# A change to a kernel

A Trainium2 kernel in raw Bass. Each change is traced through the code before it is run; then its result is given, and at the end why.

## The inputs

From the reference program:

~~~python
D_MODEL = 1024
BATCH = 1
SEQ = 256
DEPTH = 2
N_MIXERS = 2
SB_HEADS = 16
SB_HEAD_DIM = D_MODEL // SB_HEADS
Q_BLOCK = 128
RET_HEADS = 8
RET_QK_DIM = D_MODEL // RET_HEADS
RET_V_DIM = 2 * RET_QK_DIM
RET_CHUNK = 128
ROPE_BASE = 10000.0
N_EXPERTS = 16
N_GROUPS = 4
EXPERTS_PER_GROUP = N_EXPERTS // N_GROUPS
TOP_K = 2
D_EXPERT = D_MODEL // 2
N_SB = (DEPTH + 1) // 2
N_RET = DEPTH // 2
DEEPNORM_ALPHA = (2 * DEPTH) ** 0.25
DEEPNORM_BETA = (8 * DEPTH) ** -0.25
LN_EPS = 1e-5
DEPTH_2 = 1
SSM_WIDTH = D_MODEL // 2
SSM_GROUP = 16
SSM_GROUPS = SSM_WIDTH // SSM_GROUP
SSM_STATE = 64
DT_MIN = 1e-3
DT_MAX = 1e-1
ATTN_HEADS = 8
ATTN_KV_HEADS = 2
HEAD_DIM = 64
ATTN_WIDTH = ATTN_HEADS * HEAD_DIM
IDX_HEADS = 8
IDX_DIM = 32
TOPK_MAX = 256
ROPE_THETA = 10000.0
NEG_BIG = -1e30
PEER_HEADS = 8
PEER_KEYS = 128
PEER_EXPERTS = PEER_KEYS * PEER_KEYS
PEER_KEY_DIM = 128
PEER_TOPK = 16
PEER_CHUNK = 128
NORM_EPS = 1e-6
IN_WIDTH = sum(IN_SPLITS)
_drawn_inputs = setup_inputs
def setup_inputs(seed=0):
    out = dict(first_inputs(seed))
    for name, value in second_inputs(seed + 1).items():
        if name != "x":
            out[name + "_2"] = value
    return out
def setup_inputs(seed=0):
    import zlib
    import numpy as np
    out = dict(_drawn_inputs(seed))
    spreads = {}
    factors = {'ret_gn_g': 2.8,
     'a_re_2': 200.0,
     'norm_f_g_2': 22.945,
     'a_im_2': 30.376,
     'log_dt_2': 30.824,
     'b_re_2': 37.92,
     'b_im_2': 37.152,
     'c_re_2': 35.232,
     'c_im_2': 38.168}
    for name, (base, spread) in spreads.items():
        noise = np.random.default_rng([zlib.crc32(name.encode()), seed]).standard_normal(out[name].shape)
        drawn = base * np.exp(spread * noise) if base else spread * noise
        out[name] = __import__('jax').numpy.asarray(drawn.astype(out[name].dtype))
    for name, factor in factors.items():
        out[name] = (out[name] * factor).astype(out[name].dtype)
    return out
~~~

## The kernel

This version passes the check below. Parts that the changes do not touch are left out, as marked.

~~~python
from contextlib import ExitStack
import concourse.bass as bass
import numpy as np
from concourse import mybir
from concourse.alu_op_type import AluOpType as ALU
F32 = mybir.dt.float32
BF16 = mybir.dt.bfloat16
I32 = mybir.dt.int32
F32R = mybir.dt.float32r
U32 = mybir.dt.uint32
ACT = mybir.ActivationFunctionType
AX = mybir.AxisListType
P = 128
T = 256
# ... lines 15 to 24 left out
SB_HEADS = 16
SB_DIM = D // SB_HEADS
# ... lines 27 to 44 left out
MODS = 3 * KD
SPLIT_K = 2 * KD
FIRST_MODS = [(0, p) for p in range(MODS)] + [(1, p) for p in range(MODS)] + [(2, p) for p in range(SPLIT_K)]
LATER_MODS = [(2, p) for p in range(SPLIT_K, MODS)] + [(3, p) for p in range(MODS)]
# ... lines 49 to 53 left out
class Core:
    def __init__(self, nc, ctx, inputs):
# ... lines 56 to 59 left out
        self.bank = ctx.enter_context(nc.psum_tensor("bank", [P, 8, 512], F32))
        self.consts = self.sb("consts", [P, 7, P])
        self.ident = self.consts[:, 0, :]
        self.tri_neg = self.consts[:, 1, :]
        self.ones_neg = self.consts[:, 2, :]
# ... lines 65 to 75 left out
    def sb(self, name, shape, dt=F32):
        return self.ctx.enter_context(self.nc.sbuf_tensor(name, shape, dt))
# ... lines 78 to 96 left out
def fetch_chunks(sp, K, upto):
    upto = min(upto, CHUNKS)
    for n in range(K.fetched, upto):
        if n >= RING:
            sp.wait_ge(K.chunk_used, n - RING + 1)
        size = SHORT.get(n, CHUNK)
        sp.dma_start(K.ring[:, n % RING, 0:size], K.A["stream"][n, :, 0:size]).then_inc(K.landed[n % RING], 16)
    K.fetched = max(K.fetched, upto)
def wait_chunk(pe, K, n):
    pe.wait_ge(K.landed[n % RING], 16 * (n // RING + 1))
def feature_product(pe, K, n, xT, bank0, slot=None, land=None):
# ... lines 108 to 116 left out
def token_product(pe, K, n, xT, banks, cols=COLS, kt=KD, start=True, stop=True):
# ... lines 118 to 126 left out
    def __init__(self, K, scope, name, n0, x=None, x_done=False):
        split = lambda n, shape: scope.enter_context(K.nc.sbuf_tensor(f"{name}_{n}", [P] + shape, F32R))
        self.K, self.n0 = K, n0
# ... lines 130 to 205 left out
def first_buffers(K, scope):
    sb = lambda n, shape, dt=F32: scope.enter_context(K.nc.sbuf_tensor(n, shape, dt))
    K.hT = sb("hT", [P, KD, T])
    K.mod = sb("mod", [P, 3 * D])
    K.ring = sb("ring", [P, RING, CHUNK])
    K.c_row = sb("c_row", [P, D])
    K.mods, K.mod_bias = sb("mods", [P, 4, MODS]), sb("mod_bias", [P, 4, MODS])
    K.ln_cols, K.cols = sb("ln_cols", [P, 2, 4, KD]), sb("cols", [P, 2, KD])
    K.router, K.router_b = sb("router", [P, KD, EXPERTS]), sb("router_b", [P, EXPERTS])
def split_buffers(K, scope):
    K.halves = scope.enter_context(K.nc.sbuf_tensor("halves", [P, 2, KD * T], F32R))
    K.x_hi, K.x_lo = (K.halves[:, i, :].rearrange("p (k t) -> p k t", k=KD) for i in range(2))
class Modulations:
    def __init__(self, K, scope, name, blocks, slots):
        self.K, self.blocks, self.slots = K, blocks, slots
        self.ring = scope.enter_context(K.nc.sbuf_tensor(f"{name}_mod_ring", [P, slots, D], F32))
        self.junk = K.mod[:, D:2 * D].bitcast(BF16).rearrange("p (b k) -> p b k", b=2)
        self.landed = [K.sem(f"{name}_mod_in{i}") for i in range(slots)]
        self.used = K.sem(f"{name}_mod_used")
    def fetch(self, sp, first, last):
        for b in range(first, last):
            if b >= self.slots:
                sp.wait_ge(self.used, b - self.slots + 1)
            row, p = self.blocks[b]
            sp.dma_start(self.ring[:, b % self.slots, :], self.K.A["ada_t"][row, p]).then_inc(self.landed[b % self.slots], 16)
    def fold(self, dve, first, last):
        c_wide = self.K.bank[:, 6:8, :].rearrange("p b c -> p (b c)")
        for b in range(first, last):
            row, p = self.blocks[b]
            dve.wait_ge(self.landed[b % self.slots], 16 * (b // self.slots + 1))
            if b >= 2:
                dve.wait_ge(self.used, b - 1)
            dve.tensor_tensor_reduce(out=self.junk[:, b % 2, :], in0=self.ring[:, b % self.slots, :], in1=c_wide, scale=1.0, scalar=0.0,
                                     op0=ALU.mult, op1=ALU.add, accum_out=self.K.mods[:, row, p:p + 1]).then_inc(self.used, 1)
def norm_columns(dve, c, K, norm, row):
    c.do(dve.tensor_tensor(K.mods[:, row, 0:SPLIT_K], K.mods[:, row, 0:SPLIT_K], K.mod_bias[:, row, 0:SPLIT_K], ALU.add))
    shift, scale = (K.mods[:, row, i:SPLIT_K:2] for i in range(2))
# ... lines 243 to 245 left out
class GateRow:
    def __init__(self, K, name, row, banks):
        self.K, self.row, self.banks = K, row, banks
        self.column, self.diagonal, self.made, self.taken = (
            K.sem(f"{name}_gate_{s}") for s in ("column", "diagonal", "made", "taken"))
        self.diag = K.mod[:, 0:D].rearrange("p (k f) -> p k f", k=KD)
    def vector(self, dve):
        gate = self.K.mods[:, self.row, SPLIT_K:MODS]
        dve.tensor_tensor(gate, gate, self.K.mod_bias[:, self.row, SPLIT_K:MODS], ALU.add).then_inc(self.column, 1)
    def scalar_diagonal(self, act, ks=range(KD)):
        act.wait_ge(self.column, 1)
        for k in ks:
            gate = self.K.mods[:, self.row, SPLIT_K + k:SPLIT_K + k + 1]
            act.activation(self.diag[:, k, :], self.K.ident, ACT.Copy, scale=gate).then_inc(self.diagonal, 1)
    def tensor(self, pe):
        pe.wait_ge(self.diagonal, KD)
        for i in range(2):
            pe.matmul(self.K.bank[:, self.banks + i, :], self.K.ones_neg, self.diag[:, 4 * i:4 * i + 4, :], start=True,
# ... lines 264 to 291 left out
    def __init__(self, K, scope, name, s, split=False, last=False, by_half=False):
        self.K, self.s, self.split, self.last, self.by_half = K, s, split, last, by_half
# ... lines 294 to 311 left out
        K, mine = self.K, slice(tt * P, (tt + 1) * P)
# ... lines 313 to 327 left out
        K, c, s, cols = self.K, self.c, self.s, slice(half * 512, (half + 1) * 512)
# ... lines 329 to 336 left out
        K, c, s = self.K, self.c, self.s
# ... lines 338 to 344 left out
        K, c, mine = self.K, self.c, slice(tt * P, (tt + 1) * P)
# ... lines 346 to 358 left out
def stick_breaking_stage(K):
    nc = K.nc
    n0 = START["sb_in"]
    W = T + P
    act_done, dve_done, q_zeroed, zeroed = (K.sem(f"sb_{s}") for s in ("act_done", "dve_done", "q_zeroed", "v_zeroed"))
    with ExitStack() as stage:
        sb = lambda n, s: stage.enter_context(nc.sbuf_tensor(f"sb_{n}", s, F32))
        oT = sb("oT", [P, KD, T])
        mods = Modulations(K, stage, "sb", FIRST_MODS, 6)
        heads = stage.enter_context(ExitStack())
        sb = lambda n, s: heads.enter_context(nc.sbuf_tensor(f"sb_{n}", s, F32))
        qz = sb("qz", [P, SB_HEADS, T])
        kT = sb("kT", [P, KD, T])
# ... lines 372 to 378 stand in the diff
            c_in, small_in, c_wide, turned, cols_ready, h_raw, h_made, x_high, x_low, bias_ready, chain = (
                K.sem(f"ada_{s}") for s in ("c_in", "small_in", "c_wide", "turned", "cols", "h_raw", "h", "x_high", "x_low",
                                            "bias", "dve"))
            @block.sync
            def _(sp):
                sp.dma_start(K.c_row[:], K.A["c_row"].to_broadcast([P, D])).then_inc(c_in, 16)
                sp.dma_start(K.mod_bias[:], K.A["ada_b"]).then_inc(small_in, 16)
                fetch_chunks(sp, K, n0 + 1)
                mods.fetch(sp, 0, FIRST)
                fetch_chunks(sp, K, n0 + RING)
# ... lines 389 to 395 stand in the diff
                pool.memset(vz[:], 0.0).then_inc(zeroed, 1)
                products.low(pool, n0, True)
                for k in range(KD):
                    pool.wait_ge(x_high, k + 1)
                    pool.tensor_tensor(K.x_lo[:, k, :], K.hT[:, k, :], K.x_hi[:, k, :].bitcast(F32), ALU.subtract).then_inc(x_low, 1)
                for j in range(1, 6):
                    products.low(pool, n0 + j, j < 4)
            @block.tensor
            def _(pe):
                pe.wait_ge(K.loaded, 32)
                for k in range(KD):
                    for tt in range(TT):
# ... lines 408 to 421 left out
                    if j < 4:
                        products.feature_product(pe, n0 + j, b)
                    else:
                        products.token_product(pe, n0 + j, [K.bank[:, b + tt, :] for tt in range(TT)])
            def empty(eng, i, done):
                def scaled(out, src, scale):
                    if i == 0:
                        return eng.activation(out, src, ACT.Copy, scale=scale)
                    return eng.tensor_scalar(out, src, scale, None, ALU.mult)
                eng.wait_ge(q_zeroed, 1)
                for j in range(6):
                    if i == 0 and j < 5:
# ... lines 434 to 440 stand in the diff
                        "p (c t) -> p c t", c=2)
                    eng.wait_ge(K.chunk_used, n0 + j + 1)
                    if 2 <= j < 4:
                        c = 4 * (j - 2) + 2 * i
                        scaled(kT[:, c:c + 2, :], src.rearrange("p (c t) -> p c t", c=2), 1.0).then_inc(done, 1)
                        continue
                    for half in range(2):
                        lo = half * SB_DIM
                        if j < 2:
                            head = 8 * j + 4 * i + half
                            last = scaled(qz[lo:lo + SB_DIM, head:head + 3:2, :],
                                          pair[lo:lo + SB_DIM, :, :], SB_DIM ** -0.5)
# ... lines 453 to 458 left out
            def _(act):
# ... lines 460 to 470 left out
                                   ACT.Copy).then_inc(h_raw, 1)
                products.high(act, n0, True)
                act.wait_ge(bias_ready, 1)
                for k in range(KD):
                    act.wait_ge(mods.used, 2 * k + 2)
                    for i in range(2):
                        one = K.mods[:, 0, 2 * k + i:2 * k + i + 1]
                        act.activation(one, one, ACT.Identity, bias=K.mod_bias[:, 0, 2 * k + i:2 * k + i + 1]).then_inc(cols_ready, 1)
                    act.wait_ge(cols_ready, 2 * k + 2)
                    act.wait_ge(h_raw, 4)
                    act.activation(K.hT[:, k, :], K.hT[:, k, :], ACT.Identity,
                                   bias=K.mods[:, 0, 2 * k:2 * k + 1], scale=K.mods[:, 0, 2 * k + 1:2 * k + 2]).then_inc(h_made, 1)
# ... lines 483 to 488 stand in the diff
                dve.wait_ge(small_in, 16)
                c.step(dve.tensor_scalar(K.mod_bias[:, :, 1:SPLIT_K:2], K.mod_bias[:, :, 1:SPLIT_K:2], 1.0, None, ALU.add))
                c.do(dve.tensor_scalar(K.mod_bias[:, :, SPLIT_K:MODS], K.mod_bias[:, :, SPLIT_K:MODS], 1.0, None, ALU.add))
                dve.sem_inc(bias_ready, 1)
                dve.wait_ge(c_wide, 1)
                mods.fold(dve, 0, FIRST)
                empty(dve, 1, dve_done)
        z_made, z_abs, soft, sp_made, sp_masked, s_made, a_made, a_masked, o_made, o_done = (
            K.sem(f"sb_{s}") for s in ("z_made", "z_abs", "soft", "sp_made", "sp_masked", "s_made", "a_made",
                                       "a_masked", "o_made", "o_done"))
        act_chain = K.sem("sb_act")
# ... lines 500 to 536 stand in the diff
                        if h % 2 == 0 and pair >= 2:
                            pe.wait_ge(o_done, pair - 1)
                        pe.wait_ge(a_masked, h + 1)
                        parts = [(out, vz[:, 0, h, :], a[:, 0:T]), (out[:, P:T], vz[:, 1, h, :], a[:, T:W])]
                        for n, (o, v, prob) in enumerate(parts if h % 2 == 0 else parts[::-1]):
                            last = pe.matmul(o, v, prob, start=(h % 2 == 0 and n == 0), stop=(h % 2 == 1 and n == 1),
                                             skip_group_check=True)
# ... lines 544 to 551 stand in the diff
                        if h >= NB:
# ... lines 553 to 567 stand in the diff
                        act.wait_ge(z_abs, i + 1)
                        if i >= NB:
                            act.wait_ge(sp_made, i - NB + 1)
# ... lines 571 to 593 stand in the diff
        with ExitStack() as scope, nc.Block() as block:
            s = scope.enter_context(nc.sbuf_tensor("sb_norm_s", [P, TT, D], F32))
            norm = LayerNorm(K, scope, "sb", s)
            gate = GateRow(K, "sb", 0, 4)
            chain = K.sem("sb_out_dve")
            @block.sync
            def _(sp):
                mods.fetch(sp, REST + mods.slots, len(FIRST_MODS))
                fetch_chunks(sp, K, next_start("sb_out") + RING)
            @block.tensor
            def _(pe):
                def product(tt, dh):
                    wait_chunk(pe, K, n_out + dh)
# ... lines 607 to 624 left out
                router_logits(pe, K, norm, 1)
            @block.scalar
            def _(act):
                gate.scalar_diagonal(act)
                gate.scalar_take(act)
                for tt in range(TT):
                    norm.scalar_std(act, tt)
                    norm.scalar_take(act, tt)
            @block.vector
            def _(dve):
                c = Chain(dve, chain)
                dve.wait_ge(mods.used, REST)
                dve.wait_ge(K.small_loaded, 48)
# ... lines 638 to 651 stand in the diff
                norm.vector_var(dve, 1)
                norm.vector_norm(dve, 1)
                norm.vector_take(dve, 1)
def moe_stage(K, layer):
    nc = K.nc
    name = f"moe{layer}"
    n0, n_end = START[name], next_start(name)
    s_ = lambda s: K.sem(f"{name}_{s}")
    exp_ready, exp_made, group_ready, ranks_made, weights_ready, flag_ready = (
        s_(s) for s in ("exp_ready", "exp_made", "group", "ranks", "weights", "flag"))
    silu_done, prod_done, hidden_done, chain, spread, copied = (
        s_(s) for s in ("silu", "prod", "hidden", "dve", "spread", "copied"))
    with ExitStack() as stage:
# ... lines 665 to 1022 left out
        def tensor_dense(pe):
# ... lines 1024 to 1040 left out
            for n in range(EXPERTS // 2):
                if n >= 4:
                    pe.wait_ge(copied, n - 3)
                pe.matmul(K.bank[:, n % 4, :], K.ones_neg, diag[:, 2 * n:2 * n + 2, :], start=True,
# ... lines 1045 to 1116 left out
        with nc.Block() as block:
# ... lines 1118 to 1144 left out
            def _(pe):
# ... lines 1146 to 1152 left out
                pe.matmul(K.bank[:, 1, 0:GROUPS], K.tri_neg, group[:, 0, :], start=True, stop=False)
                pe.matmul(K.bank[:, 1, 0:GROUPS], K.ones_neg, group[:, 1, :], start=False, stop=True)
                pe.matmul(K.bank[:, 2, 0:GROUPS], K.tri_neg, group[:, 1, :], start=True, stop=True)
                pe.matmul(K.bank[:, 3, 0:GROUPS], K.ones_neg, group[:, 0, :], start=True, stop=False)
                pe.matmul(K.bank[:, 3, 0:GROUPS], K.ones_neg, group[:, 1, :], start=False, stop=True).then_inc(ranks_made, 1)
# ... lines 1158 to 1173 left out
            def _(act):
# ... lines 1175 to 1178 left out
                act.activation(gated_s[:, 0:1], K.ident[:, 0:1], ACT.Exp)
                act.wait_ge(exp_ready, 1)
                act.activation(ex[:], pr[:], ACT.Exp).then_inc(exp_made, 1)
# ... lines 1182 to 1185 left out
                act.activation(col[:, 5, :], col[:, 4, :], ACT.Exp).then_inc(exp_made, 1)
# ... lines 1187 to 1261 left out
def retention_stage(K):
# ... lines 1263 to 1268 left out
    s_made, decayed, o_made, o_copied, gn_in, centred = (
        s_(s) for s in ("s_made", "decayed", "o_made", "o_copied", "gn_in", "centred"))
    var_ready, std_ready, out_ready, turned, x_high, x_low, rows_in = (
        s_(s) for s in ("var", "std", "out", "turned", "x_high", "x_low", "rows_in"))
    with ExitStack() as stage:
# ... lines 1274 to 1284 left out
        mods = Modulations(K, stage, "ret", LATER_MODS, 3)
# ... lines 1286 to 1296 left out
        W = T + P
        FOLDS = {j: (3 * (j - FROM), min(3 * (j - FROM + 1), len(LATER_MODS))) for j in range(FROM, CH)}
        s_b = scr[:, :, 0:W]
# ... lines 1300 to 1305 left out
        with nc.Block() as block:
            @block.sync
            def _(sp):
# ... lines 1309 to 1312 left out
                for j in range(CH):
                    if j + 1 in FOLDS:
                        mods.fetch(sp, *FOLDS[j + 1])
# ... lines 1316 to 1324 left out
            def _(pe):
                def swap(n):
                    pe.wait_ge(act_done if n % 2 == 0 else dve_done, n // 2 + 1)
                    if n >= 2:
                        pe.wait_ge(rotated, n - 1)
                    pe.matmul(K.bank[:, 6 + n % 2, :], K.swap128, qkT[:, 2 * n:2 * n + 2, :], start=True,
                              stop=True).then_inc(swapped, 1)
                def scores(h):
                    pe.wait_ge(rotated, 5 + h // 2)
                    if h >= 1:
                        pe.wait_ge(decayed, h)
                    qT, kT = qkT[:, h, :], qkT[:, KD + h, :]
                    pe.matmul(K.bank[:, 4, 0:T], kT[:, 0:P], qT, start=True, stop=True)
                    pe.matmul(K.bank[:, 4, T:W], kT[:, P:T], qT[:, P:T], start=True, stop=True).then_inc(s_made, 1)
                def values(h):
# ... lines 1340 to 1347 left out
                    pe.matmul(K.bank[:, 5, RET_V:], s[:, T:W], v[:, h, 1, :], start=False, stop=True).then_inc(o_made, 1)
# ... lines 1349 to 1360 left out
                for j in range(4):
# ... lines 1362 to 1365 left out
                    if j >= 1:
                        swap(2 * (j - 1))
                        swap(2 * (j - 1) + 1)
                for j in range(4, 12):
# ... lines 1370 to 1372 left out
                    for i, h in enumerate(heads_of(j)):
                        scores(h)
# ... lines 1375 to 1381 left out
                    if j == 4:
                        swap(6)
                        swap(7)
# ... lines 1385 to 1461 left out
            def _(dve):
# ... lines 1463 to 1468 left out
                def rotate(n):
                    x = qkT[:, 2 * n:2 * n + 2, :]
                    two = lambda r: trig[:, r, :].unsqueeze(1).to_broadcast([P, 2, T])
                    s2 = scr[:, n % 2, :].rearrange("p (c t) -> p c t", c=2)
                    dve.wait_ge(swapped, n + 1)
                    c.step(dve.tensor_tensor(s2, K.bank[:, 6 + n % 2, :].rearrange("p (c t) -> p c t", c=2), two(1), ALU.mult))
                    c.do(dve.tensor_tensor(x, x, two(0), ALU.mult))
                    dve.tensor_tensor(x, x, s2, ALU.add).then_inc(rotated, 1)
                def fade(h):
                    dve.wait_ge(s_made, h + 1)
# ... lines 1479 to 1482 left out
                    dve.tensor_tensor(s[:, T:W], K.bank[:, 4, T:W], decay[:, h, 0:P], ALU.mult).then_inc(decayed, 1)
# ... lines 1484 to 1522 left out
                for j in range(CH):
# ... lines 1524 to 1529 left out
                    folds = [(b, b + 1) for b in range(*FOLDS.get(j, (0, 0)))]
                    if heads_of(j):
                        first, second = heads_of(j)
                        fade(first)
                        mods.fold(dve, *folds[0])
                        fade(second)
                        moments(first)
                        mods.fold(dve, *folds[1])
                        moments(second)
                        mods.fold(dve, *folds[2])
                        centre((first, second))
                    else:
                        if pair_of(j) is not None:
                            open_pair(pair_of(j))
                        for b in folds:
                            mods.fold(dve, *b)
# ... lines 1546 to 1561 left out
                    if 1 <= j <= 4:
                        rotate(2 * (j - 1))
                        rotate(2 * (j - 1) + 1)
                dve.wait_ge(mods.used, len(LATER_MODS))
# ... lines 1566 to 1576 left out
def rms_norm_turn_stage(K, name, gain, before=None, load=None, room=None, out=None):
# ... lines 1578 to 1627 left out
class Second:
    def __init__(self, K, scope, scan):
        self.K = K
        NT = S5_TILES
# ... lines 1632 to 1641 left out
        self.par, self.col = sb("s5_par", [P, 3, NT]), sb("s5_col", [P, 16, NT])
        self.c_in, self.c_parts = sb("s5_c_in", [P, 2, NT, 16]), sb("s5_c_parts", [P, 4, NT, 16])
        self.d_skip = sb("s5_d_skip", [P, 4])
        self.steps, self.quarter = sb("s5_steps", [P, T]), sb("s5_quarter", [P, 1])
        self.first_tables = sb("s5_tables_a", [P, NT * T])
        self.top, self.mx, self.total = sb("dsa_top", [P, 8]), sb("dsa_mx", [P, 2, 2]), sb("dsa_total", [P, 2, 2])
        self.ss, self.eps = sb("norm2_ss", [P, 2 * TT]), sb("norm2_eps", [P, 1])
        self.bz, self.cz = sb("s5_bz", [P, 2, NT, P], scan), sb("s5_cz", [P, 2, NT, P], scan)
        self.par_in, self.c_loaded, self.rope_in = (K.sem(f"second_{n}") for n in ("par_in", "c_in", "rope_in"))
        self.b_in = [K.sem(f"second_b_in{i}") for i in range(4)]
        self.rope = K.c_row[:].rearrange("p (a b t) -> p a b t", a=2, b=2)
    def more_tables(self, scope):
        self.last_tables = scope.enter_context(self.K.nc.sbuf_tensor("s5_tables_b", [P, S5_TILES * T], F32))
    def load(self, sp):
        A = self.K.A
        for i, n in enumerate(("a_re", "a_im", "log_dt")):
            sp.dma_start(self.par[:, i, :], A[n]).then_inc(self.par_in, 16)
        for j in range(0, S5_TILES, 4):
            sp.dma_start(self.bz[:, :, j:j + 4, :], A["b_channel"][:, :, j:j + 4, :]).then_inc(self.b_in[j // 4], 16)
            if j == 0:
                for i, n in enumerate(("c_re", "c_im")):
                    sp.dma_start(self.c_in[:, i, :, :], A[n]).then_inc(self.c_loaded, 16)
# ... lines 1664 to 1671 stand in the diff
    n_in, n_gates, n_glu, n_last, n_ssm, n_attn, n_out = (
        START[n] for n in ("in2", "gates", "w_glu", "last_gate", "ssm_up", "attn_up", "w_out2"))
    s_ = lambda s: K.sem(f"mix_{s}")
    unit_made, unit_taken, short_made, swapped, rotated, zeroed, chain = (
        s_(s) for s in ("unit_made", "unit_taken", "short_made", "swapped", "rotated", "zeroed", "dve"))
    angle_ready, angle_done, coef_ready, steps_ready, pool_chain, c_ready = (
        s_(s) for s in ("angle_ready", "angle_done", "coef", "steps", "pool", "c_ready"))
    abs_made = s_("abs")
    turns_made, frac_made, tab_done, bu_made, bu_used, s_ready, y_made, y_taken = (
        s_(s) for s in ("turns", "frac", "tab", "bu_made", "bu_used", "states", "y_made", "y_taken"))
    group_made, group_taken, gelu_done, sig_done, y_ready, gates_open, ssm_made, ssm_taken = (
        s_(s) for s in ("group_made", "group_taken", "gelu", "sig", "y_ready", "gates_open", "ssm_made", "ssm_taken"))
    idx_made, relu_done, score_ready, score_masked, pick_ready, pick_masked = (
# ... lines 1685 to 1692 left out
    tab_parts = [part[:].rearrange("p (j i t) -> p j i t", j=NT // 2, i=2) for part in (S.first_tables, S.last_tables)]
# ... lines 1694 to 1705 left out
    kT = S.yaT[:, 0:2, :]
    C = lambda i: S.col[:, i, :]
    units = [(tt, j) for tt in range(TT) for j in range(4)]
    pair = lambda n: [S.qT[:, 0:2, :], S.qT[:, 2:4, :], kT, S.qiT[:]][n]
    halves = lambda a: a.rearrange("p (c t) -> p c t", c=2)
    own = lambda tt: slice(tt * P, (tt + 1) * P)
    with nc.Block() as block:
# ... lines 1713 to 1720 left out
        def _(pool):
# ... lines 1722 to 1729 left out
            wide = lambda i: C(i).unsqueeze(2).to_broadcast([P, NT, 16])
# ... lines 1731 to 1754 left out
        def _(pe):
            def unit(i):
                n, q = n_in + i // 4, i % 4
                if q == 0:
                    wait_chunk(pe, K, n)
                if i >= 4:
                    pe.wait_ge(unit_taken, i - 3)
                w = K.ring[:, n % RING, :].rearrange("p (k c) -> p k c", k=KD)
                for k in range(KD):
                    last = pe.matmul(K.bank[:, UNIT_BANKS[q], 0:T], w[:, k, q * P:(q + 1) * P], K.hT[:, k, :],
                                     start=(k == 0), stop=(k == KD - 1))
                last.then_inc(K.chunk_used if q == 3 else unit_made, 1)
# ... lines 1767 to 1789 left out
            def swap(n):
                pe.wait_ge(unit_taken, (6, 8, 12, 12)[n])
                if n >= 1:
                    pe.wait_ge(rotated, n)
                out = K.bank[:, 5, :]
                if n == 2:
                    pe.matmul(out[:, 0:T], K.swap64, kT[:, 0, :], start=True, stop=True)
                    pe.matmul(out[:, T:], K.swap32, kT[:, 1, :], start=True, stop=True).then_inc(swapped, 1)
                else:
                    pe.matmul(out, K.swap32 if n == 3 else K.swap64, pair(n), start=True, stop=True).then_inc(swapped, 1)
# ... lines 1800 to 1826 left out
                    pe.wait_ge(relu_done, n - 1)
                for r in range(2):
                    h = first + r
                    last = pe.matmul(K.bank[:, n % 2, r * T:r * T + (tt + 1) * P], S.qiT[:, h // 4, own(tt)],
                                     S.kiz[:, h % 4, 0:(tt + 1) * P], start=True, stop=True)
                last.then_inc(idx_made, 1)
            for i in range(4):
                unit(i)
            inputs_of(0)
            unit(4)
            for j in range(NT):
                if j >= 1:
# ... lines 1839 to 1854 stand in the diff
                    index(2 * (j - 12))
                    index(2 * (j - 12) + 1)
            outputs_of(NT - 1)
            def logits(n):
                tt, j = units[n]
                if n < 2:
                    pe.wait_ge(bu_used, NT)
                else:
                    pe.wait_ge(l_used, n - 1)
                for h in range(2):
                    last = pe.matmul(K.bank[:, 2 + n % 2, h * T:h * T + (tt + 1) * P], S.qT[:, j, own(tt)],
                                     S.kz[:, h, 0:(tt + 1) * P], start=True, stop=True)
# ... lines 1867 to 1977 left out
        def _(act):
# ... lines 1979 to 1989 left out
            def take_unit(i):
# ... lines 1991 to 1995 left out
                to = (S.uT[:, q, :] if n == 0 else S.qT[:, q, :] if n == 1 else
                      (kT[:, 0, :], S.qiT[:, 0, :], S.qiT[:, 1, :], kT[:, 1, :])[q])
# ... lines 1998 to 2027 left out
            act.activation(C(0), S.par[:, 2, :], ACT.Exp).then_inc(angle_done, 1)
            act.wait_ge(angle_ready, 1)
            act.activation(C(2), C(1), ACT.Exp).then_inc(angle_done, 1)
# ... lines 2031 to 2037 left out
            take_unit(2)
            take_unit(3)
            turns(4, 8)
            tables(1)
            take_unit(4)
            turns(8, 16)
            tables(2)
            take_unit(5)
            tables(3)
            take_unit(6)
            tables(4)
            for i in range(7, 12):
# ... lines 2050 to 2056 stand in the diff
                if j >= 12:
                    relu(2 * (j - 12))
                    relu(2 * (j - 12) + 1)
            act.wait_ge(y_taken, 4)
            act.activation(S.yT[:], S.yT[:], ACT.Gelu_apprx_tanh).then_inc(gelu_done, 1)
            act.wait_ge(group_made, 4)
            act.activation(sig[:, 0:2, :], halves(K.bank[:, 6, :]), ACT.Sigmoid).then_inc(group_taken, 1)
            act.wait_ge(K.chunk_used, n_glu + 1)
            act.activation(sig[:, 2:4, :], halves(K.bank[:, 7, :]), ACT.Sigmoid).then_inc(group_taken, 1)
            act.wait_ge(group_taken, 8)
            act.sem_inc(sig_done, 1)
            act.activation(gates[:, 0, :, :], gates[:, 0, :, :], ACT.Sigmoid).then_inc(gates_open, 1)
            act.activation(gates[:, 1, :, 0:COLS], gates[:, 1, :, 0:COLS], ACT.Sigmoid).then_inc(gates_open, 1)
            def exponentials(n):
# ... lines 2071 to 2073 left out
                for h in range(2):
                    last = act.activation(lg[:, n % 2, h, 0:w], lg[:, n % 2, h, 0:w], ACT.Exp, bias=S.mx[:, n % 2, h:h + 1],
# ... lines 2076 to 2127 left out
        def _(dve):
# ... lines 2129 to 2193 left out
            def rotate(n):
                x, s2 = pair(n), scr[:, 1, :, :]
                which = S.rope[:, 1 if n == 3 else 0, :, :]
                two = lambda r: which[:, r, :].unsqueeze(1).to_broadcast([P, 2, T])
                if n == 2:
                    two = lambda r: S.rope[:, :, r, :]
                dve.wait_ge(S.rope_in, 48)
                dve.wait_ge(swapped, n + 1)
                c.step(dve.tensor_tensor(s2, halves(K.bank[:, 5, :]), two(1), ALU.mult))
                c.do(dve.tensor_tensor(x, x, two(0), ALU.mult))
                if n != 2:
                    dve.tensor_tensor(x, x, s2, ALU.add).then_inc(rotated, 1)
                    dve.wait_ge(rotated, n + 1)
                    return
                dve.wait_ge(zeroed, 3)
                for h in range(2):
                    r = slice(64 * h, 64 * h + 64)
                    c.step(dve.tensor_tensor(S.kz[r, h, :], kT[r, 0, :], s2[r, 0, :], ALU.add))
                for h in range(4):
                    r = slice(32 * h, 32 * h + 32)
                    last = dve.tensor_tensor(S.kiz[r, h, :], kT[r, 1, :], s2[r, 1, :], ALU.add)
                    if h < 3:
                        c.step(last)
                last.then_inc(rotated, 1)
                c.settle()
                dve.wait_ge(rotated, n + 1)
# ... lines 2220 to 2239 left out
                c.do(dve.match_replace(work[:, 0:w], S.top[:], src, TAKEN))
            def picked(tt):
                w = (tt + 1) * P
                c.do(dve.tensor_scalar(work[:, 0:w], work[:, 0:w], 0.5 * TAKEN, -NEG, ALU.is_lt, ALU.mult))
                dve.tensor_scalar(bias[:, tt, 0:w], work[:, 0:w], NEG, None, ALU.add).then_inc(pick_ready, 1)
                dve.wait_ge(pick_ready, tt + 1)
            angles()
            fractions(0)
            coefficients()
            fractions(1)
            for j in range(NT):
                tile(j)
                if j % 4 == 0 and j:
# ... lines 2253 to 2262 stand in the diff
            take(3)
            weigh(6)
            weigh(7)
            for r in range(SEL // 8):
                pick_round(0, r)
            picked(0)
            dve.wait_ge(gelu_done, 1)
            dve.wait_ge(sig_done, 1)
            dve.tensor_tensor(S.yT[:], S.yT[:], sig, ALU.mult).then_inc(y_ready, 1)
            def scores(n):
                tt, j = units[n]
                w = (tt + 1) * P
                if j == 0:
                    dve.wait_ge(pick_masked, tt + 1)
                dve.wait_ge(l_made, n + 1)
                if n >= 2:
                    dve.wait_ge(p_turned, n - 1)
                x = lg[:, n % 2, :, 0:w]
                dve.scalar_tensor_tensor(x, K.bank[:, 2 + n % 2, :].rearrange("p (h s) -> p h s", h=2)[:, :, 0:w], 0.125,
                                         bias[:, tt, 0:w].unsqueeze(1).to_broadcast([P, 2, w]), ALU.mult,
                                         ALU.add).then_inc(l_used, 1)
                dve.wait_ge(l_used, n + 1)
                c.do(dve.tensor_reduce(S.mx[:, n % 2, :], x, AX.X, ALU.max))
                dve.tensor_scalar(S.mx[:, n % 2, :], S.mx[:, n % 2, :], -1.0, None, ALU.mult).then_inc(max_ready, 1)
# ... lines 2287 to 2306 left out
            for i in range(len(units) + 2):
                if i < len(units):
                    scores(i)
# ... lines 2310 to 2379 left out
class ValueRoom:
    def __init__(self, K):
        self.K = K
    def row(self, scope, name, dt, width=D, side="right"):
        return scope.enter_context(self.K.nc.sbuf_tensor(f"peer_{name}", [P, width], dt, side=side))
# ... lines 2385 to 2394 left out
class ExpertKeys:
# ... lines 2396 to 2422 left out
    def fetch(self, sp, n):
        sp.dma_start(self.u[:, n % U_SLOTS, :, :], self.K_A["peer_u"][n]).then_inc(self.u_in[n % U_SLOTS], 16)
# ... lines 2425 to 2435 left out
def peer_query_stage(K, S, products, scores, first):
    nc = K.nc
    n_wq, n_keys = START["peer_wq"], START["peer_keys"]
    act_done, dve_done, s_made = (K.sem(f"peerq_{s}") for s in ("act_done", "dve_done", "s_made"))
    with ExitStack() as stage, nc.Block() as block:
        qT = S.first_tables[:].rearrange("p (h t) -> p h t", t=T)
        @block.sync
        def _(sp):
            fetch_chunks(sp, K, CHUNKS)
            sp.wait_ge(products.used, 4 * products.Q)
            for n in range(U_SLOTS):
                first.fetch(sp, n)
        @block.tensor
        def _(pe):
# ... lines 2450 to 2453 left out
            for n in range(8):
# ... lines 2455 to 2462 left out
                last.then_inc(s_made, 1)
# ... lines 2464 to 2470 left out
        def _(act):
# ... lines 2472 to 2476 left out
            for n in range(0, 8, 2):
                act.wait_ge(s_made, n + 1)
                act.activation(scores[:, n // 4, n % 4 * 512:(n % 4 + 1) * 512], K.bank[:, n, :], ACT.Copy)
            first.first_high(act)
        @block.vector
        def _(dve):
# ... lines 2483 to 2485 left out
            for n in range(1, 8, 2):
                dve.wait_ge(s_made, n + 1)
                dve.tensor_copy(scores[:, n // 4, n % 4 * 512:(n % 4 + 1) * 512], K.bank[:, n, :])
# ... lines 2489 to 2494 left out
def peer_stage(K, first, scores, scores_scope, h_hi, h_lo, h_scope, over, stage, route, out):
# ... lines 2496 to 2509 left out
    v = [scores[:, 0, 1024:2048], scores[:, 1, 1024:2048], u_slot[1]]
# ... lines 2511 to 2519 left out
    a_hot, b_hot = (scores[:, i, 0:2 * QT * P].rearrange("p (b q i) -> p b q i", b=2, q=QT) for i in range(2))
# ... lines 2521 to 2535 left out
    with nc.Block() as block:
# ... lines 2537 to 2566 left out
        def _(pe):
# ... lines 2568 to 2580 left out
            def unit(m, b):
                pe.wait_ge(a_ready, m + 1)
                pe.wait_ge(b_ready, m + 1)
                pe.wait_ge(g_used, m + 1)
                for q in range(QT):
                    last = pe.matmul(K.bank[:, 3 + b, q * P:(q + 1) * P], a_hot[:, b, q, :], b_hot[:, b, q, :],
                                     start=True, stop=True)
                last.then_inc(g_made, 1)
# ... lines 2589 to 2594 left out
            with pe.Fori(0, EARLY // (2 * U_SLOTS)) as g:
                for r in range(2 * U_SLOTS):
                    n = g * (2 * U_SLOTS) + (EARLY + r)
                    tile(n, r % U_SLOTS, taken, g * (2 * U_SLOTS) + (r + 1))
                    unit(g * (2 * U_SLOTS) + r, r % 2)
            for r in range(EARLY // (2 * U_SLOTS) * 2 * U_SLOTS, PK - EARLY):
                tile(EARLY + r, r % U_SLOTS, taken, r + 1)
                if r < UNITS:
                    unit(r, r % 2)
# ... lines 2604 to 2640 left out
        def _(act):
# ... lines 2642 to 2657 left out
            for tt in range(TT):
                act.wait_ge(exp_ready, tt + 1)
                act.activation(sel[:, 2, tt, :], sel[:, 2, tt, :], ACT.Exp).then_inc(exp_done, 1)
# ... lines 2661 to 2697 left out
        def _(dve):
# ... lines 2699 to 2701 left out
            for tt in range(TT):
                for h in range(PK_HEADS):
                    for half in range(2):
                        m = 2 * h + half
                        top_sixteen(dve, c, val[:, half, :], idx[:, half, :], scores[:, tt, m * PK:(m + 1) * PK])
# ... lines 2707 to 2811 left out
def program(nc, inputs, out):
    with ExitStack() as ctx:
        K = Core(nc, ctx, inputs)
        with ExitStack() as scope:
# ... lines 2816 to 2828 left out
            with ExitStack() as second:
# ... lines 2830 to 2836 left out
                scores = scores_scope.enter_context(nc.sbuf_tensor("peer_scores", [P, TT, 2048], F32, side="right"))
        with ExitStack() as peer, ExitStack() as route:
            keys = ExpertKeys(K, peer, route)
            peer_query_stage(K, S, queries, scores, keys)
            K.recycle_sems()
            peer_stage(K, keys, scores, scores_scope, h_hi, h_lo, h_scope, over, peer, route, out)
# ... lines 2843 to 2880 left out
    before = np.exp((n + 1.0 + P - 1.0 - m) * lg)
# ... lines 2882 to 2955 left out
~~~

## The check

Each version is built for the chip and then run in the instruction-level simulator with its race detector on. The run must end, and the outputs must be finite and agree with the reference within bounds. A version can fail by a data race, a semaphore race, a deadlock, NaN or inf, wrong values, a read of memory that it has not written, or a refusal by the build. The simulator fills memory that was never written with NaN and refuses most reads of bytes that still belong to an earlier tile.

## Change 1, to the kernel above

~~~diff
--- before.py
+++ after.py
@@ -372,7 +372,7 @@
         vz = sb("vz", [P, TT, SB_HEADS, P])
         STEP, FIRST = 3, SPLIT_K
         HEAD_MODS = FIRST + 6 * STEP
-        REST = HEAD_MODS + 2 + SB_HEADS
+        REST = HEAD_MODS + SB_HEADS
         FIRST_BANKS = (0, 1, 4, 5)
         with ExitStack() as scope, nc.Block() as block:
             products = SplitProducts(K, scope, "sb_in", n0, (K.x_hi, K.x_lo), True)
@@ -389,7 +389,7 @@
                 for j in range(6):
                     mods.fetch(sp, FIRST + STEP * j, FIRST + STEP * (j + 1))
                     fetch_chunks(sp, K, n0 + j + 1 + RING)
-                mods.fetch(sp, HEAD_MODS, HEAD_MODS + mods.slots)
+                mods.fetch(sp, HEAD_MODS, HEAD_MODS + STEP)
             @block.gpsimd
             def _(pool):
                 pool.memset(qz[:], 0.0).then_inc(q_zeroed, 1)
@@ -434,7 +434,7 @@
                         products.high(eng, n0 + j + 1, j + 1 < 4)
                     if j == 4:
                         eng.wait_ge(zeroed, 1)
-                    if i == 1:
+                    if i == 1 and j < 5:
                         mods.fold(eng, FIRST + STEP * j, FIRST + STEP * (j + 1))
                     src = K.bank[:, 2 * j % 6 + i, :]
                     pair = K.bank[:, FIRST_BANKS[2 * i]:FIRST_BANKS[2 * i] + 2, 0:T] if j == 0 else src.rearrange(
@@ -483,6 +483,7 @@
                     act.wait_ge(h_made, k + 1)
                     act.activation(K.x_hi[:, k, :], K.hT[:, k, :], ACT.Copy).then_inc(x_high, 1)
                 empty(act, 0, act_done)
+                act.preload_act_table_set("natural_log_exp_and_others")
             @block.vector
             def _(dve):
                 c = Chain(dve, chain)
@@ -500,37 +501,31 @@
         with nc.Block() as block:
             NB = 3
             zabs, soft_b, sp_b, a_b = (sb(n, [P, NB, W]) for n in ("zabs", "softb", "spb", "ab"))
-            zbank = lambda h: K.bank[:, h % 2, 0:W]
-            sbank = lambda h: K.bank[:, 2 + h % 2, 0:W]
+            zbank = lambda h: K.bank[:, h % 4, 0:W]
             def diagonal(buf):
                 return buf.rearrange("p (b q) -> p b q", q=P)[:, 0:3:2, :]
             @block.sync
             def _(sp):
-                mods.fetch(sp, HEAD_MODS + mods.slots, REST + mods.slots)
+                mods.fetch(sp, HEAD_MODS + STEP, REST + mods.slots)
             @block.tensor
             def _(pe):
-                def scores(h, out, tile, stop):
-                    if tile == 0:
-                        return pe.matmul(out[:, 0:T], kT[:, h // 2, 0:P], qz[:, h, :], start=True, stop=stop)
-                    return pe.matmul(out[:, T:W], kT[:, h // 2, P:T], qz[:, h, P:T], start=True, stop=stop)
-                for i in range(SB_HEADS + 3):
+                for i in range(SB_HEADS + 4):
                     if i < SB_HEADS:
-                        if i >= 2:
-                            pe.wait_ge(sp_made, i - 1)
-                        scores(i, zbank(i), 0, True)
-                        scores(i, zbank(i), 1, True).then_inc(z_made, 1)
-                    h = i - 1
+                        if i >= 4:
+                            pe.wait_ge(a_made, i - 3)
+                        z = zbank(i)
+                        pe.matmul(z[:, 0:T], kT[:, i // 2, 0:P], qz[:, i, :], start=True, stop=True)
+                        pe.matmul(z[:, T:W], kT[:, i // 2, P:T], qz[:, i, P:T], start=False, stop=True,
+                                  skip_group_check=True).then_inc(z_made, 1)
+                    h = i - 2
                     if 0 <= h < SB_HEADS:
-                        if h >= 2:
-                            pe.wait_ge(a_made, h - 1)
-                        scores(h, sbank(h), 0, False)
                         pe.wait_ge(sp_masked, h + 1)
-                        sp = sp_b[:, h % NB, :]
-                        pe.matmul(sbank(h)[:, P:T], K.ones_neg, sp[:, T:W], start=False, stop=False)
-                        pe.matmul(sbank(h)[:, 0:T], K.tri_neg, sp[:, 0:T], start=False, stop=True)
-                        scores(h, sbank(h), 1, False)
-                        pe.matmul(sbank(h)[:, T:W], K.tri_neg, sp[:, T:W], start=False, stop=True).then_inc(s_made, 1)
-                    h = i - 3
+                        sp, z = sp_b[:, h % NB, :], zbank(h)
+                        pe.matmul(z[:, P:T], K.ones_neg, sp[:, T:W], start=False, stop=False, skip_group_check=True)
+                        pe.matmul(z[:, 0:T], K.tri_neg, sp[:, 0:T], start=False, stop=True, skip_group_check=True)
+                        pe.matmul(z[:, T:W], K.tri_neg, sp[:, T:W], start=False, stop=True,
+                                  skip_group_check=True).then_inc(s_made, 1)
+                    h = i - 4
                     if h >= 0:
                         pair, a = h // 2, a_b[:, h % NB, :]
                         out = K.bank[:, 4 + pair % 2, 0:T]
@@ -544,8 +539,8 @@
                         last.then_inc(o_made, 1)
             @block.vector
             def _(dve):
-                mods.fold(dve, HEAD_MODS, HEAD_MODS + 2)
-                for i in range(SB_HEADS + 4):
+                mods.fold(dve, FIRST + 5 * STEP, HEAD_MODS)
+                for i in range(SB_HEADS + 5):
                     h = i - 1
                     if 0 <= h < SB_HEADS:
                         dve.wait_ge(soft, 2 * h + 2)
@@ -553,15 +548,14 @@
                             dve.wait_ge(s_made, h - NB + 1)
                         dve.scalar_tensor_tensor(sp_b[:, h % NB, :], zbank(h), 0.0, soft_b[:, h % NB, :], ALU.max,
                                                  ALU.add).then_inc(sp_made, 1)
-                        mods.fold(dve, HEAD_MODS + 2 + h, HEAD_MODS + 3 + h)
-                    h = i - 4
+                        mods.fold(dve, HEAD_MODS + h, HEAD_MODS + 1 + h)
+                    h = i - 5
                     if h >= 0 and h % 2 == 1:
                         dve.wait_ge(o_made, h + 1)
                         dve.tensor_copy(oT[:, h // 2, :], K.bank[:, 4 + h // 2 % 2, 0:T]).then_inc(o_done, 1)
             @block.scalar
             def _(act):
-                act.preload_act_table_set("natural_log_exp_and_others")
-                for i in range(SB_HEADS + 1):
+                for i in range(SB_HEADS + 2):
                     if i < SB_HEADS:
                         act.wait_ge(z_made, i + 1)
                         act.activation(zabs[:, i % NB, :], zbank(i), ACT.Abs).then_inc(z_abs, 1)
@@ -571,23 +565,23 @@
                         act.activation(zabs[:, i % NB, :], zabs[:, i % NB, :], ACT.Exp, scale=-1.0).then_inc(soft, 1)
                         act.wait_ge(soft, 2 * i + 1)
                         act.activation(soft_b[:, i % NB, :], zabs[:, i % NB, :], ACT.Ln, bias=1.0).then_inc(soft, 1)
-                    h = i - 1
+                    h = i - 2
                     if h >= 0:
                         act.wait_ge(s_made, h + 1)
                         if h >= NB:
                             act.wait_ge(o_made, h - NB + 1)
-                        act.activation(a_b[:, h % NB, :], sbank(h), ACT.Exp).then_inc(a_made, 1)
+                        act.activation(a_b[:, h % NB, :], zbank(h), ACT.Exp).then_inc(a_made, 1)
             @block.gpsimd
             def _(pool):
                 mask = dict(compare_op=ALU.is_gt, fill=0.0, base=0, pattern=[[0, 2], [1, P]], channel_multiplier=-1)
-                for i in range(SB_HEADS + 1):
+                for i in range(SB_HEADS + 2):
                     if i < SB_HEADS:
                         pool.wait_ge(sp_made, i + 1)
                         d = diagonal(sp_b[:, i % NB, :])
                         pool.affine_select(out=d, in_=d, **mask).then_inc(sp_masked, 1)
-                    if i >= 1:
-                        pool.wait_ge(a_made, i)
-                        d = diagonal(a_b[:, (i - 1) % NB, :])
+                    if i >= 2:
+                        pool.wait_ge(a_made, i - 1)
+                        d = diagonal(a_b[:, (i - 2) % NB, :])
                         pool.affine_select(out=d, in_=d, **mask).then_inc(a_masked, 1)
         heads.close()
         n_out = START["sb_out"]
@@ -638,14 +632,14 @@
                 gate.vector(dve)
                 norm_columns(dve, c, K, 0, 1)
                 norm.start(dve)
-                mods.fold(dve, REST, REST + 5)
+                mods.fold(dve, REST, REST + 6)
                 dve.wait_ge(gate.taken, 2)
                 norm.vector_half(dve, 0, 0, 0)
-                mods.fold(dve, REST + 5, REST + 8)
+                mods.fold(dve, REST + 6, REST + 9)
                 norm.vector_half(dve, 1, 0, 1)
                 norm.vector_var(dve, 0)
                 norm.vector_norm(dve, 0)
-                mods.fold(dve, REST + 8, len(FIRST_MODS))
+                mods.fold(dve, REST + 9, len(FIRST_MODS))
                 norm.vector_half(dve, 2, 1, 0)
                 norm.vector_take(dve, 0)
                 norm.vector_half(dve, 3, 1, 1)
@@ -1664,8 +1658,12 @@
         sp.dma_start(self.rope[:, 0, :, :], A["rope64"]).then_inc(self.rope_in, 16)
         sp.dma_start(self.rope[:, 1, :, :], A["rope32"]).then_inc(self.rope_in, 16)
         sp.dma_start(self.d_skip[:], A["d_skip"]).then_inc(self.rope_in, 16)
+UNITS_AT = {0: (5,), 1: (6,), 2: (7, 8), 3: (9,), 4: (10,), 5: (11,)}
+SWAPS_AT = {3: 0, 6: 1, 8: 2, 11: 3}
+ROTATIONS_AT = {4: 0, 6: 1, 9: 2, 11: 3}
+HALVES_FROM = {7: 0, 8: 2, 9: 3, 10: 4, 11: 6, 12: 7, 13: 8, 14: 9, 15: 11, 16: 12}
 def gate_halves(j):
-    return range(3 * (j - 8) // 2, 3 * (j - 7) // 2)
+    return range(HALVES_FROM[j], HALVES_FROM[j + 1])
 def second_mixer_stage(K, S, queries):
     nc = K.nc
     NT = S5_TILES
@@ -1839,16 +1837,14 @@
                     outputs_of(j - 1)
                 if j + 1 < NT:
                     inputs_of(j + 1)
-                if j in (3, 4):
-                    swap(j - 3)
-                if j in (8, 9):
-                    swap(j - 6)
-                if j < 7:
-                    unit(5 + j)
-                if j == 7:
+                for i in UNITS_AT.get(j, ()):
+                    unit(i)
+                if j in SWAPS_AT:
+                    swap(SWAPS_AT[j])
+                if j == 6:
                     short(0)
                     short(1)
-                if j >= 8:
+                if j >= 7:
                     for h in gate_halves(j):
                         gate_half(h // 2, n_gates + h // 4, h % 2)
                 if j >= 12:
@@ -2050,7 +2046,7 @@
                 take_unit(i)
             take_short(0)
             take_short(1)
-            for j in range(8, NT):
+            for j in range(7, NT):
                 for h in gate_halves(j):
                     if h % 2:
                         take_gate(h // 2, n_gates + h // 4, h // 4, ACT.Copy)
@@ -2253,10 +2249,8 @@
                     take(j // 4 - 1)
                 if j < 3:
                     fractions(j + 2)
-                if j in (4, 5):
-                    rotate(j - 4)
-                if j in (9, 10):
-                    rotate(j - 7)
+                if j in ROTATIONS_AT:
+                    rotate(ROTATIONS_AT[j])
                 if j >= 13:
                     weigh(2 * (j - 13))
                     weigh(2 * (j - 13) + 1)
~~~

### Trace

1. The hunks in order.
- `REST` goes from `HEAD_MODS + 2 + SB_HEADS` to `HEAD_MODS + SB_HEADS`.
- The last fetch of the first block ends at `HEAD_MODS + STEP`, and `empty` skips its fold at j = 5.
- `preload_act_table_set` moves to the end of ACT's first block.
- The head block drops `sbank`. `zbank` rotates over banks 0..3 and holds the scores and then the accumulated sum. Lags become 2 (sp product), 4 (values) and 5 (copy out).
- The norm block's folds are split 6/3/5.
- The second mixer gets tables for units, swaps, rotations and gate halves, and `short` moves to j = 6.

2. Fold counts. `SPLIT_K` = 16 and `MODS` = 24, so `FIRST_MODS` has 24+24+16 = 64 blocks. FIRST = 16, HEAD_MODS = 34, REST = 50, slots = 6. In block one, folds reach 16 for the start and then 16+15 = 31. The fetch of b = 34, 35, 36 waits for `used` at 29, 30, 31. The last value is exactly what the block produces, so there is no hang. In block two, fetch(37, 56) waits for 32..51-1 = 50. Folds are 31..33, then 34+h for h = 0..15, ending with `used` at 50. Block three fetches 56..63, waiting for 51..58, and folds 50..55, 56..58, 59..63. Every block is folded once, in order.

3. Do the ring slots or `landed` go wrong at the block edge? Blocks 31..33 sit in slots 1, 2, 3, and 34..36 in slots 4, 5, 0. Slot 0 last held block 30, whose fold gives `used` = 31, and that is awaited. Slot 1 is refilled by b = 37 only at `used` >= 32, after fold 31. `landed` for b = 31 is awaited at 16·6, and a second DMA on that slot is never in flight. `mods` lives in the `stage` scope, so it survives. The norm block needs row 0 columns 16..23 (blocks 16..23) and row 1 columns 0..15 (blocks 24..39). `dve.wait_ge(mods.used, REST)` at 50 covers both.

4. Accumulation in one bank. `z[:, 0:T]` has start=True, which by the Trainium skill's PSUM page clears the bits of the whole 2 KiB bank in all written quadrants and sets columns 0..255. `z[:, T:W]` has start=False and finds clear bits, so it overwrites and sets them. W = 384 fits 512. Later, `z[:, P:T]`, `z[:, 0:T]` and `z[:, T:W]` all add with start=False onto set bits. No other start lands in that bank in between, since heads h+1..h+3 use other banks. The sum is z plus the same `_neg` products as before: ones for columns P:T, tri for 0:T, tri for T:W. Engine reads do not alter the bits, and the page allows a synchronised read in mid-group. The values agree.

5. Does PE write a bank while ACT or DVE reads it? For head h, Abs waits `z_made` h+1. DVE's max reads after `soft` 2h+2, so after Abs. PE's accumulation waits `sp_masked` h+1, which Pool gives after `sp_made` h+1, so both reads are over. Exp waits `s_made` h+1. The next start on that bank is head h+4, with `pe.wait_ge(a_made, i - 3)` = h+1, which is Exp of head h. At i = 4 it waits for 1, at i = 15 for 12. All five accesses of the bank are chained. Values use banks 4 and 5, and folds read 6 and 7.

6. The three-slot buffers. `sp_b` at head h waits `s_made` h-2, so head h-3's products have completed. `soft_b` waits `sp_made` i-2, so head i-3 has been read. `a_b` waits `o_made` h-2, so head h-3's value product is complete. `zabs[i % 3]` is rewritten on ACT after later `soft` waits covered the Ln of i-3. NB = 3 still suffices although the lags grew.

7. Can the longer lags make a cycle? PE trip i needs Exp of head i-4 (ACT trip i-2, which needs PE trip i-2's products), `sp_masked` for head i-2, and `a_masked` for head i-4. `sp_masked` i-2 is on Pool trip i-2, whose earlier entry is the a-mask of head i-5 from ACT trip i-3. DVE makes sp of head i-2 on trip i-1, after copying at most head i-7, whose `o_made` is PE trip i-3. ACT trip i needs `s_made` of head i-2 from PE trip i and `o_made` of head i-5 from PE trip i-1, and PE trip i waits only on older ACT work. `o_done` for an even head h needs the copy of head h-3 on DVE trip h+2, before PE trip h+4. Ends: PE 20 trips reach h = 15, ACT and Pool 18 reach 15, DVE 21 reaches 15. No cycle.

8. The table preload. It now follows the last Copy of `empty`. Abs, Exp and Ln come next. The ScalarE page puts exp and ln in that set and abs in every set. No other function intervenes in the printed head block.

9. Second mixer units. Units 5..11 appear once each, in order. Unit 8 at j = 2 waits `unit_taken` 5, unit 9 at j = 3 waits 6, unit 10 at j = 4 waits 7, unit 11 at j = 5 waits 8. ACT takes 7 after `tables(4)`, which presumably rests on `fractions(4)`, issued on DVE after `tile(2)`; that needs `inputs_of(2)` from PE j = 1. So PE at j = 5 can proceed. The `tables` body is left out.

10. Swaps and rotations. Swap 0 at PE j = 3 meets rotate 0 at DVE j = 4. Swap 1 at j = 6 waits `rotated` 1 (DVE j = 4) and `unit_taken` 8. Rotate 1 at DVE j = 6 follows `tile(6)`, whose inputs PE issued at j = 5. Swap 2 at j = 8 waits `rotated` 2 and 12 takes, rotate 2 is at 9. Swap 3 at j = 11 waits `rotated` 3, rotate 3 is at 11. No ring forms, and all rotations precede `index(0)` at j = 12. Could a unit now share bank 5 with a swap? `UNIT_BANKS` is left out. `unit` waits only for `unit_taken` and, at q == 0, for its chunk, and the earlier order already put units 8..11 after swaps without a `rotated` wait, so any q on bank 5 would have been unordered there. That excludes bank 5 as a unit bank.

11. Gate halves. The ranges for j = 7..15 are 0-1, 2, 3, 4-5, 6, 7, 8, 9-10, 11: twelve, each once. ACT iterates from 7 with the same function, and `HALVES_FROM[16]` exists. Chunk order remains units, short, gates. The waits and banks inside `gate_half` and `short` are left out. A constant there tied to `rotated` 4 or to bank 5 would be a hazard, but nothing printed shows one.

12. Nothing printed fails. The riskiest access is the reuse of the z bank for the accumulated sum and for head i. It is closed by `pe.wait_ge(a_made, i - 3)` and by `sp_masked` before the accumulation. What remains open is the unseen gate and short code. The forecast is a pass.

Verdict before the run: it passes the check (chance of passing: 83 in 100).

### Result

The version passed the check. It also gave the right result on a Trainium2 chip.

## Why change 1 passed

A near version deadlocked:

~~~text
DeadlockException: Deadlock detected!
simulate(): machine quiescent with 5 timeline(s) still parked — deadlock:
  Core 0: SP waits for DVE, DVE waits for PL, PL waits for SP.
  The program has branches, so an instruction said to be still to come may never run.
  Core 0: SP is stuck at I-138 (DMACopy, kernel.py:230): sb_mod_used (Sem117) is 31 and must be >= 32. DVE I-15625 (ISA, kernel.py:238) would add 1, but comes 4 instructions after I-1038, where DVE is stuck; 32 more instructions would add to it.
[cut]
~~~

From that version to this one (the hunks that bear on the fault; 5 others are left out):

~~~diff
--- before.py
+++ after.py
@@ -390,5 +390,5 @@
                     mods.fetch(sp, FIRST + STEP * j, FIRST + STEP * (j + 1))
                     fetch_chunks(sp, K, n0 + j + 1 + RING)
-                mods.fetch(sp, HEAD_MODS, HEAD_MODS + mods.slots)
+                mods.fetch(sp, HEAD_MODS, HEAD_MODS + STEP)
             @block.gpsimd
             def _(pool):
@@ -507,5 +507,5 @@
             @block.sync
             def _(sp):
-                mods.fetch(sp, HEAD_MODS + mods.slots, REST + mods.slots)
+                mods.fetch(sp, HEAD_MODS + STEP, REST + mods.slots)
             @block.tensor
             def _(pe):
~~~

The easiest place to break is the edge between the first head block and the next. `fetch` makes block b wait for `used` at b - 5, since `slots` is 6. The first block now folds only 0..30, because `empty` skips its fold at j = 5, so `used` ends there at 31. Folds 31..33 moved into the next block.

`mods.fetch(sp, HEAD_MODS, HEAD_MODS + STEP)` issues blocks 34, 35, 36, which wait for 29, 30, 31. All of these can be met before the block ends. The rest starts at `HEAD_MODS + STEP` = 37 in the next block, where fold 31 supplies the 32 that block 37 needs.

The near version fetched up to `HEAD_MODS + mods.slots` = 40 in the first block. Its block 37 waited for 32, and the message says just that: `sb_mod_used` "is 31 and must be >= 32". The missing increment comes 4 instructions after the one where DVE is stuck. Its "32 more instructions" fit folds 32..63 after fold 31. DVE waiting for PL and PL for SP is likely the engines joining at the end of the block; the message does not name that join. The rule comes from the code and the message: a wait inside a block cannot rest on an increment issued only after that block.

The trace in hindsight. The forecast was right. Step 2 decided it: 31 folds in the first block against the wait of block 36 at 31, "exactly what the block produces". Step 3 closed the slot reuse at the same edge. 

Step 9 rested on the left-out `tables` body ("presumably"), step 10 inferred that no unit uses bank 5 from the order of the passing code, and step 11 left the waits in `gate_half` and `short` open. The pass shows that these waits resolve with the new tables and that the race detector found nothing; it does not show the contents of `UNIT_BANKS`. The chip run gave the right result too.

To carry over. When folds move across a block boundary, compare the highest count that the producer reaches before the block ends with the wait of the last prefetch issued inside it, and shrink the prefetch by as many blocks as folds were moved out.
